# A change to a kernel

A Trainium2 kernel in raw Bass. Each change is traced through the code before it is run; then its result is given, and at the end why.

## The inputs

From the reference program:

~~~python
D_MODEL = 1024
BATCH = 1
SEQ = 256
DEPTH = 2
HEAD_DIM = 64
A_HEADS = 8
A_KV = 2
B_HEADS = 8
B_KV = 2
C_HEADS = 16
D_FF = 2816
GRID_W = 64
Q_BLOCK = 128
WINDOW = 128
NA_KH = 8
NA_KW = 16
ROPE_THETA = 10000.0
EPS = 1e-6
EVEN_IN = (A_HEADS + 2 * A_KV + B_HEADS + 2 * B_KV) * HEAD_DIM
EVEN_OUT = (A_HEADS + B_HEADS) * HEAD_DIM
ODD_IN = 3 * C_HEADS * HEAD_DIM
ODD_OUT = C_HEADS * HEAD_DIM
NEG_INF = -1e30
DEPTH_2 = 1
N_META = 16
BLK = 128
META_BLK = BLK
MLA_HEADS = 6
MLA_Q_RANK = 256
MLA_KV_RANK = 128
MLA_NOPE = 64
MLA_ROPE = 32
MLA_V = 64
DIFF_HEADS = 4
DIFF_QK = 32
DIFF_V = 2 * DIFF_QK
SWA_HEADS = 6
SWA_KV_HEADS = 2
SWA_HD = 64
REL_BUCKETS = 32
REL_MAX_DIST = 128
N_BIAS_HEADS = DIFF_HEADS + SWA_HEADS
D_FF_2 = -(-(8 * D_MODEL) // (3 * 256)) * 256
NEG_INF_2 = -1e30
D_IN = sum(IN_WIDTHS)
IN_OFFSETS = tuple(sum(IN_WIDTHS[:i + 1]) for i in range(len(IN_WIDTHS) - 1))
D_MIX = MLA_HEADS * MLA_V + DIFF_HEADS * DIFF_V + SWA_HEADS * SWA_HD
def setup_inputs(seed=0):
    out = dict(first_inputs(seed))
    for name, value in second_inputs(seed + 1).items():
        if name != "x":
            out[name + "_2"] = value
    return out
def setup_inputs(seed=0):
    import zlib
    import numpy as np
    out = dict(_drawn_inputs(seed))
    spreads = {}
    factors = {'a_q_norm': 5.744,
     'a_k_norm': 6.304,
     'b_sink': 8.0,
     'c_rel_bias': 2.761,
     'attn_norm_2': 3.943,
     'mla_q_norm_2': 8.0,
     'mla_kv_norm_2': 8.0,
     'diff_lambda_2': 64.0,
     'diff_subln_2': 39.177,
     'swa_sinks_2': 43.236,
     'ffn_norm_2': 4.041,
     'final_norm_2': 8.119}
    for name, (base, spread) in spreads.items():
        noise = np.random.default_rng([zlib.crc32(name.encode()), seed]).standard_normal(out[name].shape)
        drawn = base * np.exp(spread * noise) if base else spread * noise
        out[name] = __import__('jax').numpy.asarray(drawn.astype(out[name].dtype))
    for name, factor in factors.items():
        out[name] = (out[name] * factor).astype(out[name].dtype)
    return out
~~~

## The kernel

This version passes the check below. Parts that the changes do not touch are left out, as marked.

~~~python
import math
from contextlib import ExitStack
import numpy as np
import concourse.bass as bass
from concourse import mybir
F32 = mybir.dt.float32
F32R = mybir.dt.float32r
ACT = mybir.ActivationFunctionType
ALU = mybir.AluOpType
AX = mybir.AxisListType
P = 128
D = 1024
SEQ = 256
TT = SEQ // P
KT = D // P
FF = 2816
FT = FF // P
# ... lines 18 to 22 left out
GRID_W = 64
ROWS = SEQ // GRID_W
KH, KW = 8, 16
META = 16
KEYS2 = SEQ + META
KEY_AT = (0, P + META)
META_AT = P
SEEN = (P + META, KEYS2)
# ... lines 31 to 33 left out
N_BIAS = 10
REACH = KEYS2 - 1
NB_DIST = REACH + SEQ + 1
# ... lines 37 to 54 left out
M_DK, M_DV, M_SK, M_SV, M_CKV, M_KR, M_KRR, M_TMP1, M_TMP2, M_V, M_SQ, M_ROT = (
    0, 256, 512, 640, 768, 896, 928, 1056, 1088, 1120, 1504, 1632)
MWORK = 2144
MROWS = 64
# ... lines 59 to 108 left out
def constants():
    parts = constant_parts()
# ... lines 111 to 115 left out
    return (np.concatenate(list(parts.values()) + turned_tables() + latent_tables(), 1).astype(np.float32), onehot.astype(np.float32))
# ... lines 117 to 160 left out
N_PB = 4
ALL_UNITS = EVEN_U + ODD_U + SECOND_U
SECOND_PAIRS = [SECOND_U[i:i + 2] for i in range(0, len(SECOND_U), 2)]
# ... lines 164 to 196 left out
        out += [2 * 416 if kind == "second" and 6 <= i < 10 else BLK for i in range(n)]
    return out
def build(nc, a, out):
    ctx = ExitStack()
    with ctx:
        def sb(name, shape, dt=F32):
            return ctx.enter_context(nc.sbuf_tensor("sb_" + name, shape, dt))
        def sem(name):
            return ctx.enter_context(nc.semaphore(name))
# ... lines 206 to 213 stand in the diff
        work = sb("work", [P, TT, WORK])
        mwork = sb("mwork", [P, MWORK])
        qt = sb("qt", [P, 11, SEQ])
        kt = sb("kt", [P, 10, KEYS2])
        prob = sb("prob", [P, N_PB, TT, KEYS2])
        prob_t = sb("prob_t", [P, 2, 3 * SEQ])
        bias_t = sb("bias_t", [P, N_BT, TT, KEYS2])
        const = sb("const", [P, N_CONST])
        small = sb("small", [P, 640])
        ones = sb("ones", [P, P])[:, :]
        gain_rows = sb("gain_rows", [9 * KT, P])[:, :]
        gain_t = sb("gain_t", [P, 10 * KT])[:, :]
        row6 = sb("row6", [P, SEQ])[:, :]
# ... lines 227 to 230 left out
        axial = sb("axial", [P, 2, TT, HD])
        head_gain = sb("head_gain", [P, 2 * HD])
# ... lines 233 to 237 left out
        dist_dram = nc.dram_tensor("dist_dram", [N_BIAS, 2, NB_DIST], F32, kind="Internal").ap()
        near_dram = nc.dram_tensor("near_dram", [16, GRID_W, 2 * ROWS - 1, GRID_W], F32, kind="Internal").ap()
        far_dram = nc.dram_tensor("far_dram", [N_BIAS, SEQ, KEYS2], F32, kind="Internal").ap()
        gu = ctx.enter_context(nc.psum_tensor("gu", [P, 2, 2, 512], F32))
# ... lines 242 to 268 left out
        def out_pair(kind, pair):
# ... lines 270 to 274 left out
            return act_t[:, at, :]
# ... lines 276 to 327 left out
        proj_ready, head_sums, head_rstd, prep_done = sem("proj_ready"), sem("head_sums"), sem("head_rstd"), sem("prep_done")
        meta_ready, job_done, job_copied = sem("meta_ready"), sem("job_done"), sem("job_copied")
        meta_exchanged = sem("meta_exchanged")
# ... lines 331 to 361 left out
        MIX = {
# ... lines 363 to 384 left out
        def _(sp):
            def load(n, slot, src, width):
# ... lines 387 to 389 left out
                sp.dma_start(dst, src).then_inc(loaded[slot], 16)
            def ffn_loads(n0, gate, up, down):
# ... lines 392 to 397 left out
                def rows(n, slot, f):
                    src = down[bass.ds(f * P, P), :].rearrange("p (k c) -> p k c", k=1)
                    load(n, slot % RING, src, (1, D))
                columns(n0, n0, 0)
                first = 0
                if n0 == 0:
# ... lines 404 to 407 left out
                    first = 1
                with sp.Fori(first, FT // 2 - 2) as i:
# ... lines 410 to 480 left out
        def _(pool):
# ... lines 482 to 486 left out
            def sum_inner_squares():
                acc = sq_acc[:, 1, :]
                pool.wait_ge(inner_squares, 2)
                chain(nc.gpsimd.tensor_tensor(acc, inner_sq[:, 0, :], inner_sq[:, 1, :], ALU.add))
                pool.wait_ge(inner_squares, 3)
                chain(nc.gpsimd.tensor_tensor(acc, acc, inner_sq[:, 2, :], ALU.add))
                pool.wait_ge(inner_squares, 4)
                chain(nc.gpsimd.tensor_tensor(acc, acc, inner_sq[:, 3, :], ALU.add))
                nc.gpsimd.tensor_tensor(acc[:, 0:SEQ], acc[:, 0:SEQ], acc[:, SEQ:2 * SEQ], ALU.add).then_inc(inner_added, 1)
            def power(dst, src, rows=P):
                return nc.gpsimd.tensor_tensor(dst, src, minus_half[0:rows, :].broadcast_to([rows, src.shape[1]]), ALU.pow)
            def norm_rstd(j):
                i, c = INDEX[j], RSTD_COL[j]
                if j == 0:
                    pool.wait_ge(row_squares, TT)
                    chain(nc.gpsimd.tensor_scalar(mean_sq[:, c:c + TT], sq_sum[:, c:c + TT], 1.0 / D, EPS, ALU.mult, ALU.add))
# ... lines 503 to 507 left out
                if j == 7:
# ... lines 509 to 513 left out
                    chain(nc.gpsimd.tensor_scalar(m7, m7, 1.0, EPS, ALU.mult, ALU.add))
# ... lines 515 to 518 left out
            def rows_rstd(done, count, rows, c, sem_out):
                pool.wait_ge(done, count)
                chain(nc.gpsimd.tensor_scalar(mean_sq[0:rows, c:c + 1], sq_sum[0:rows, c:c + 1], 1.0 / D, EPS, ALU.mult, ALU.add))
                power(rstd[0:rows, c:c + 1], mean_sq[0:rows, c:c + 1], rows).then_inc(sem_out, 1)
            def head_norm(count, c0, c1, width, rows=P):
                pool.wait_ge(head_sums, count)
                chain(nc.gpsimd.tensor_scalar(hmean[0:rows, c0:c1], hsum[0:rows, c0:c1], 1.0 / width, EPS, ALU.mult, ALU.add))
                nc.gpsimd.tensor_tensor(hrstd[0:rows, c0:c1], hmean[0:rows, c0:c1],
                                        minus_half[0:rows, :].broadcast_to([rows, c1 - c0]), ALU.pow).then_inc(head_rstd, 1)
            def scale_latents():
# ... lines 529 to 538 left out
                v = mwork[0:MROWS, M_CKV:M_CKV + P]
                nc.gpsimd.tensor_scalar(v, v, hrstd[0:MROWS, 4:5], None, ALU.mult).then_inc(latent_scaled, 1)
            def rope_key(v, cos, sin, tmp1, tmp2, outs, rows):
# ... lines 542 to 545 left out
                return nc.gpsimd.tensor_tensor(outs.rearrange("p (r c) -> p r c", r=4), both(tmp1), both(tmp2), ALU.add)
# ... lines 547 to 565 left out
            def axial_keys():
                pool.wait_ge(tables_ready, 1)
                pool.wait_ge(prep_done, 1)
                pool.wait_ge(proj_ready, 2)
                pool.wait_ge(head_rstd, 1)
                parts = lambda z: z.rearrange("p (h a c) -> p h a c", h=2, a=2)
                for t in range(TT):
# ... lines 573 to 576 left out
                    for c1, c2 in ((0, 16), (16, 0)):
                        ins = nc.gpsimd.tensor_tensor(parts(t2)[:, :, :, c1:c1 + 16], parts(v)[:, :, :, c2:c2 + 16], sn[:, :, :, c1:c1 + 16], ALU.mult)
                    chain(ins)
                    chain(nc.gpsimd.tensor_tensor(t1, t1, t2, ALU.add))
# ... lines 581 to 585 left out
            def query_scales():
# ... lines 587 to 589 left out
                for pair in range(4):
# ... lines 591 to 595 left out
                    chain(nc.gpsimd.tensor_scalar(m, m, 1.0 / HD, EPS, ALU.mult, ALU.add))
                    chain(power(m, m))
                    nc.gpsimd.tensor_tensor(per_token(hrstd), per_token(hmean), both(r_scale), ALU.mult).then_inc(head_rstd, 1)
            def expand_biases():
# ... lines 600 to 602 left out
                for at, key, n in ((KEY_AT[0], 0, P), (KEY_AT[1], P, P), (META_AT, -META, META)):
                    table_at = 0 if at == META_AT else NB_DIST
                    src = bass.AP(dist_dram.tensor, table_at + REACH + key, [[2 * NB_DIST, N_BIAS], [-1, SEQ], [1, n]])
                    pool.dma_start(far_dram[:, :, at:at + n], src).then_inc(expanded, 16)
            def near_table():
                pool.wait_ge(x_updated, 4 * INDEX[2] + 4)
                n_rows = 2 * ROWS - 1
                for r in range(n_rows):
                    src = bass.AP(a["c_rel_bias"].tensor, (KH - ROWS + r) * 31 + KW - 1, [[15 * 31, 16], [-1, GRID_W], [1, GRID_W]])
                    pool.dma_start(near_dram[:, :, r, :], src).then_inc(near_gathered, 16)
                pool.wait_ge(near_gathered, 16 * n_rows)
                halves_of = [near_rows[GRID_W * i:GRID_W * (i + 1)].rearrange("p h r c -> p h (r c)") for i in range(2)]
                for g in range(2):
# ... lines 616 to 623 left out
                    for r in range(0, 4 * n_rows, 2):
                        nc.gpsimd.tensor_tensor(rows[:, r:r + 2], rows[:, r:r + 2], mask, ALU.add).then_inc(near_masked, 1)
# ... lines 626 to 632 left out
            def load_constants():
                pool.dma_start(const[:, P:], a["const"][:, P:N_CONST]).then_inc(consts_loaded, 16)
                for dst, src in [(k_gain, a["a_k_norm"][0]), (sub_gain, a["diff_subln_2"][0]),
                                 (sinks[:, 0:8], a["b_sink"][0]), (sinks[:, 8:14], a["swa_sinks_2"][0]),
                                 (lam_in, a["diff_lambda_2"][0].rearrange("a b -> (a b)"))]:
                    pool.dma_start(dst, src[None, :].broadcast_to([P, src.shape[0]])).then_inc(consts_loaded, 16)
                for dst, src in [(meta_x[0:META, :], a["meta_tokens_2"]), (onehot[:, 0:NB_DIST], a["onehot"][:, 0:NB_DIST]),
                                 (far_mask, a["onehot"][0:N_BIAS, NB_DIST:]), (onehot[:, NB_DIST:], a["rel_bias_2"])]:
                    pool.dma_start(dst, src).then_inc(consts_loaded, 16)
                g = a["mla_q_norm_2"][0].rearrange("(k z c) -> k z c", c=1, z=P)
                for dst, src in [(cq_gain_col[:, 0:1], g[0]), (cq_gain_col[:, 1:2], g[1]),
                                 (ckv_gain_col, a["mla_kv_norm_2"][0].rearrange("(z c) -> z c", c=1))]:
                    pool.dma_start(dst, src).then_inc(consts_loaded, 16)
# ... lines 646 to 664 left out
            def load_biases(b0, n):
                pool.wait_ge(expanded, 16 * 3)
                pool.wait_ge(near_stored, 64)
                for b in range(b0, b0 + n):
                    if b >= N_BT:
                        pool.wait_ge(max_ready, LAST_OF_BIAS[b - N_BT] + 1)
                    for i in range(2):
                        if b < 16:
                            dst = bias_t[GRID_W * i:GRID_W * (i + 1), b % N_BT, :, 0:SEQ]
                            src = bass.AP(near_dram.tensor, (b * GRID_W * (2 * ROWS - 1) + ROWS - 1 - i) * GRID_W,
                                          [[(2 * ROWS - 1) * GRID_W, GRID_W], [-2 * GRID_W, TT], [1, SEQ]])
                        else:
                            dst = bias_t[:, b % N_BT, i, 0:SEEN[i]]
                            head = b - 16 if b < 16 + DIFF_H else DIFF_H + SWA_ORDER[b - 16 - DIFF_H]
                            src = far_dram[head, i * P:(i + 1) * P, 0:SEEN[i]]
                        pool.dma_start(dst, src).then_inc(bias_loaded[b % N_BT], 16)
# ... lines 681 to 683 left out
            for step in PLAN:
# ... lines 685 to 709 left out
                if step[0] == "mix" and step[2] == "second":
# ... lines 711 to 713 left out
                    head_norm(8, 4, 5, 128, MROWS)
# ... lines 715 to 722 left out
            chain(nc.gpsimd.tensor_scalar(mean_sq[:, c + 1:c + 2], last_means[:, 0:1], last_means[:, 1:2], EPS, ALU.add, ALU.add))
            power(rstd[:, c + 1:c + 2], mean_sq[:, c + 1:c + 2]).then_inc(out_rstd, 1)
        @block.scalar
        def _(act):
            def split_hi(n, slot, loads, w=BLK, first=False):
                act.wait_ge(loaded[slot], 16 * loads)
                if not first:
# ... lines 730 to 734 left out
            def norm(j):
# ... lines 736 to 744 left out
                for b in range(4):
                    act.wait_ge(x_updated, 4 * i + b + 1)
                    for k in (2 * b, 2 * b + 1):
                        nc.scalar.activation(act_t[:, k, 0:SEQ], x[:, k, :], ACT.Copy, scale=gain_t[:, g + k:g + k + 1]).then_inc(h_hi, 1)
# ... lines 749 to 762 left out
            def meta_to_hi():
                act.wait_ge(meta_turned, 1)
                src = y[:, 2, 0:KT * META].rearrange("p (k c) -> p k c", k=KT)
                for d in range(2):
                    ins = nc.scalar.activation(meta_v[:, :, d, d, :], src, ACT.Copy)
# ... lines 768 to 818 left out
                        def split(c):
                            split_hi(base + c, (n0 + 3 * b + c) % RING, i + loads_of(n0 + 3 * b + c))
# ... lines 821 to 861 left out
            def copy_probs(un):
                act.wait_ge(probs_turned, un.t + 1)
                if un.u >= SECOND_U[0].u:
                    first = un if un.diff or un.t % 2 == 0 else ALL_UNITS[un.u - 1]
                    act.wait_ge(pv_done, first.t)
# ... lines 867 to 902 left out
            def latent_copy(step):
# ... lines 904 to 921 left out
                else:
                    ins = nc.scalar.activation(mwork[0:MROWS, M_V:M_V + MLA_H * HD], bank[0:MROWS, 0:MLA_H * HD], ACT.Copy)
                ins.then_inc(latent_copied, 1)
            def exchange(c0, w, src):
                nc.scalar.activation(mwork[32:MROWS, c0:c0 + w], src[0:32, :], ACT.Copy)
                return nc.scalar.activation(mwork[0:32, c0:c0 + w], src[32:MROWS, :], ACT.Copy)
            def second_mix(n0):
                t0 = RSTD_COL[7]
                over_rms = [rstd[:, t0 + t:t0 + t + 1] for t in range(TT)]
                used = MIX["second"][4]
                def split(m):
                    split_any(n0 + AHEAD + m)
# ... lines 934 to 936 left out
                exchange(M_DK, 512, y[:, 1, :]).then_inc(meta_exchanged, 1)
# ... lines 938 to 940 left out
                ins.then_inc(proj_ready, 1)
# ... lines 942 to 948 left out
                    nc.scalar.activation(kt[:, c, :], y[:, 2 + c, 0:KEYS2], ACT.Copy).then_inc(k_copied, 1)
                split(6)
                for un in SECOND_PAIRS[0]:
                    exp(un)
                split(7)
                for j, pair in enumerate(SECOND_PAIRS):
                    if j:
                        for un in SECOND_PAIRS[j - 1]:
                            if un.t is not None:
# ... lines 958 to 967 stand in the diff
                        act.wait_ge(block_used, n0 + 12)
                        exchange(M_SK, 256, gu[:, 0, 1, 0:256]).then_inc(meta_exchanged, 1)
                        for t in range(TT):
                            ins = nc.scalar.activation(wcol(t, S_SK, 256), gu[:, 1, 1, t * SEQ:(t + 1) * SEQ], ACT.Copy, scale=over_rms[t])
                        ins.then_inc(proj_ready, 1)
                    if j == 3:
                        act.wait_ge(k_turned, 3)
                        nc.scalar.activation(kt[:, 2, :], gu[:, 1, 1, 0:KEYS2], ACT.Copy).then_inc(k_copied, 1)
                    if j < 4:
                        split(8 + 2 * j)
                    for step in {4: (0, 1, 2), 5: (7, 8), 6: (10, 11, 12)}.get(j, ()):
                        latent_copy(step)
                    if j == 4:
                        split(15)
                    if pair[0].diff:
                        copy_probs(pair[1])
                    else:
# ... lines 985 to 992 left out
                    if j == 1:
                        act.wait_ge(proj_ready, used + 2)
# ... lines 995 to 998 left out
                        act.wait_ge(meta_ready, 2)
                        nc.scalar.activation(mwork[0:MROWS, M_SQ:M_SQ + P], mwork[0:MROWS, M_CKV:M_CKV + P], ACT.Square,
                                             accum_out=hsum[0:MROWS, 4:5]).then_inc(head_sums, 1)
                    if j < 3:
                        split(9 + 2 * j)
                    for step in {4: (3, 5), 5: (9,)}.get(j, ()):
# ... lines 1005 to 1009 left out
            def even_mix(n0):
# ... lines 1011 to 1019 left out
                ins.then_inc(proj_ready, 1)
# ... lines 1021 to 1029 left out
                ins.then_inc(proj_ready, 1)
# ... lines 1031 to 1038 left out
                def split(c):
                    split_any(n0 + AHEAD + 4 + c)
# ... lines 1041 to 1047 left out
                act.wait_ge(proj_ready, 2)
# ... lines 1049 to 1073 left out
            def mix(kind, n0):
# ... lines 1075 to 1084 left out
                for j, (c0, w) in enumerate(groups):
# ... lines 1086 to 1094 left out
                    ins.then_inc(proj_ready, 1)
# ... lines 1096 to 1108 left out
            for at, src in ((6, a["final_norm"]), (7, a["ffn_norm_2"][0]), (8, a["attn_norm_2"][0])):
                act.dma_start(gain_rows[KT * at:KT * (at + 1), :], src.rearrange("(k p) -> k p", p=P)).then_inc(gains_loaded, 16)
# ... lines 1111 to 1127 left out
        def _(dve):
# ... lines 1129 to 1149 left out
            def to_x(version, b, scale):
# ... lines 1151 to 1153 left out
                else:
# ... lines 1155 to 1158 left out
                    src = mixed({2: "even", 5: "odd", 7: "second"}.get(version, "ffn"), b)
                    if version == 7 and b == 0:
                        dve.wait_ge(x_scaled, 2)
                    ins = nc.vector.scalar_tensor_tensor(out=x_bank(b), in0=src, scalar=scale, in1=x_bank(b), op0=ALU.mult, op1=ALU.add)
                ins.then_inc(x_updated, 1)
            def to_lo(j, b):
                i, g = INDEX[j], GAIN_COL[j]
                for k in (2 * b, 2 * b + 1):
                    dve.wait_ge(h_hi, 8 * i + k + 1)
                    nc.vector.scalar_tensor_tensor(out=act_t[:, k, SEQ:], in0=x[:, k, :], scalar=gain_t[:, g + k:g + k + 1],
                                                   in1=act_t[:, k, 0:SEQ].bitcast(F32), op0=ALU.mult, op1=ALU.subtract).then_inc(h_split, 1)
# ... lines 1170 to 1190 left out
            def add_squares(j):
                i, acc = INDEX[j], sq_acc[:, 0, :]
                dve.wait_ge(squares, 4 * i - 2)
                chain(nc.vector.tensor_tensor(acc, x_sq[:, 0, :], x_sq[:, 1, :], ALU.add))
                dve.wait_ge(squares, 4 * i - 1)
                chain(nc.vector.tensor_tensor(acc, acc, x_sq[:, 2, :], ALU.add))
                dve.wait_ge(squares, 4 * i)
                chain(nc.vector.tensor_tensor(acc, acc, x_sq[:, 3, :], ALU.add))
                nc.vector.tensor_tensor(acc[:, 0:SEQ], acc[:, 0:SEQ], acc[:, SEQ:2 * SEQ], ALU.add).then_inc(sums_added, 1)
            def mean_of(j):
                dve.wait_ge(sums_made, INDEX[j])
                c = RSTD_COL[j]
                if j == 7:
                    c6 = RSTD_COL[INNER]
                    nc.vector.tensor_scalar(mean_sq[:, c6:c6 + TT], y[:, 0, 0:TT], 1.0 / D, EPS, ALU.mult, ALU.add)
                    ins = nc.vector.tensor_scalar(mean_sq[:, c:c + TT], y[:, 0, TT:2 * TT], 1.0 / D, None, ALU.mult)
                else:
                    ins = nc.vector.tensor_scalar(mean_sq[:, c:c + TT], y[:, 0, 0:TT], 1.0 / D, EPS, ALU.mult, ALU.add)
# ... lines 1209 to 1221 left out
            def meta_to_lo():
                dve.wait_ge(meta_hi, 1)
                src = y[:, 2, 0:KT * META].rearrange("p (k c) -> p k c", k=KT)
                for d in range(2):
                    ins = nc.vector.tensor_tensor(meta_v[:, :, d, 1 - d, :], src, meta_v[:, :, d, d, :].bitcast(F32), ALU.subtract)
# ... lines 1227 to 1240 left out
            def add_half(tile, b, w):
                dve.wait_ge(half_copied, tile * 2 + (w + 1))
                nc.vector.tensor_tensor(sums[:, b, w, :], gu[:, b, w, 0:SEQ], halves[:, b, w, :], ALU.add).then_inc(gu_summed, 1)
# ... lines 1244 to 1246 left out
            def gate(tile, b):
                dve.wait_ge(tanh_done, tile + 1)
                nc.vector.scalar_tensor_tensor(out=gated[:, b, :], in0=tanhs[:, b, :], scalar=1.0, in1=sums[:, b, 0, :],
                                               op0=ALU.add, op1=ALU.mult).then_inc(gated_ready, 1)
# ... lines 1251 to 1303 left out
            def rope(v, cos, sin, half, outs, tmp1, tmp2):
# ... lines 1305 to 1312 left out
                for i in range(tiles):
                    for o in outs:
                        ins = nc.vector.tensor_tensor(o[:, i], tmp1[:, i], tmp2[:, i], ALU.add)
# ... lines 1316 to 1318 left out
            def head_sums_of(c0, n, s0):
                sums_v = hsum[:, s0:s0 + TT * n].rearrange("p (t h) -> p t h", t=TT)
                nc.vector.tensor_reduce(sums_v, heads_of(c0, n), AX.X, ALU.add).then_inc(head_sums, 1)
# ... lines 1322 to 1327 left out
            def even_groups(n0):
                def split(i):
                    split_any(n0 + AHEAD + i)
# ... lines 1331 to 1338 left out
                def turn_query(c):
# ... lines 1340 to 1348 left out
                    nc.vector.tensor_tensor(qt[:, (c + 4) % 8, :], work[:, 0, E_Q1:E_Q1 + SEQ], work[:, 0, E_Q2:E_Q2 + SEQ],
                                            ALU.add).then_inc(q_ready, 1)
# ... lines 1351 to 1353 left out
                dve.wait_ge(proj_ready, 1)
# ... lines 1355 to 1396 left out
            def turn_rot(i):
# ... lines 1398 to 1403 left out
                nc.vector.tensor_tensor(qt[0:rows, 8 + i, :], tmp[:, 0:SEQ], tmp[:, SEQ:], ALU.add).then_inc(rot_copied, 1)
            def copy_second_probs(j):
                first, un = SECOND_PAIRS[j]
                if un.diff:
                    return
                dve.wait_ge(probs_turned, un.t + 1)
                dve.wait_ge(pv_done, first.t)
                nc.vector.tensor_copy(prob_t[:, un.t % 2, 0:2 * SEQ], y[:, turn_bank(un), :]).then_inc(probs_t_ready, 1)
            def second_mix(n0):
# ... lines 1413 to 1428 stand in the diff
                dve.wait_ge(rows_copied, 1)
                chunk_out(0, n0)
                split(4)
                split(5)
                chunk_out(1, n0)
                split(6)
                for un in SECOND_PAIRS[0]:
                    scores(un)
                for un in SECOND_PAIRS[0]:
# ... lines 1438 to 1483 left out
            def scores(un):
# ... lines 1485 to 1491 left out
                src = gu[:, un.u % 2, 0, :]
                if un.bias is None and not un.mask:
                    chain(nc.vector.tensor_reduce(neg_max[:, b, :], src.rearrange("p (t c) -> p t c", t=TT), AX.X, ALU.max, negate=True))
# ... lines 1495 to 1502 left out
                for t in range(TT):
                    w = width_of(un, t)
                    ins = nc.vector.tensor_tensor_reduce(out=prob[:, b, t, 0:w], in0=src[:, score_cols(un, t)], in1=added[:, t, 0:w], scale=1.0, scalar=-3e38,
                                                         op0=ALU.add, op1=ALU.max, accum_out=neg_max[:, b, t:t + 1])
# ... lines 1507 to 1512 left out
            def normalise(un):
                b = un.u % N_PB
                dve.wait_ge(exp_ready, un.u + 1)
                if un.sink is not None:
                    chain(nc.vector.tensor_tensor(p_sum[:, b, :], p_sum[:, b, :], e_sink[:, b, :], ALU.add))
# ... lines 1518 to 1521 left out
                if un.diff and un.diff[1]:
                    chain(nc.vector.tensor_scalar(p_rcp[:, b, :], p_rcp[:, b, :], lam, None, ALU.mult))
                    for t in range(TT):
                        w = width_of(un, t)
                        ins = nc.vector.scalar_tensor_tensor(out=prob[:, b, t, 0:w], in0=prob[:, b, t, 0:w], scalar=p_rcp[:, b, t:t + 1],
                                                             in1=prob[:, (b - 1) % N_PB, t, 0:w], op0=ALU.mult, op1=ALU.add)
# ... lines 1528 to 1568 left out
            def diff_sums():
# ... lines 1570 to 1574 left out
                nc.vector.tensor_reduce(hsum[:, 8:16].rearrange("p (t h) -> p t h", t=TT), tmp, AX.X, ALU.add).then_inc(head_sums, 1)
# ... lines 1576 to 1590 left out
            def sinks_lambda_distances():
# ... lines 1592 to 1595 left out
                nc.vector.tensor_reduce(lam_s, lam_prod.rearrange("p (a c) -> p a c", a=2), AX.X, ALU.add).then_inc(lam_sums, 1)
                dve.wait_ge(dist_done, 1)
                for c0, c1, bank in ((0, 512, 3), (512, NB_DIST, 1)):
                    nc.vector.tensor_copy(dist_bias[:, 0, c0:c1], y[0:N_BIAS, bank, 0:c1 - c0])
                    ins = nc.vector.tensor_tensor(dist_bias[:, 1, c0:c1], y[0:N_BIAS, bank, 0:c1 - c0], far_mask[:, c0:c1], ALU.add)
                ins.then_inc(dist_ready, 1)
            def finish_lambda():
                dve.wait_ge(lam_exp, 1)
                chain(nc.vector.tensor_tensor(lam, lam_e[:, 1:2], lam_e[:, 0:1], ALU.subtract))
                chain(nc.vector.tensor_scalar(lam, lam, -LAM_INIT, None, ALU.add))
# ... lines 1606 to 1655 left out
        def _(pe):
# ... lines 1657 to 1671 left out
            def column_sums(j):
                pe.wait_ge(sums_added, INDEX[j])
                if j == 7:
                    pe.wait_ge(inner_added, 1)
                for s in range(2 if j == 7 else 1):
                    for t in range(TT):
                        ins = nc.tensor.matmul(y[:, 0, s * TT + t:s * TT + t + 1], sq_acc[:, s, t * P:(t + 1) * P],
                                               ones[:, 0:1], start=True, stop=True)
                ins.then_inc(sums_made, 1)
            def first_tile(n, j):
                i = INDEX[j]
                for k in range(KT):
                    pe.wait_ge(h_split, 8 * i + k + 1)
                    for w in range(2):
# ... lines 1686 to 1689 left out
                        parts = [(w_hi, 2 * SEQ), (w_lo, SEQ)]
                        if k == KT - 1:
                            parts.reverse()
                        for q, (part, width) in enumerate(parts):
                            ins = nc.tensor.matmul(gu[:, 0, w, 0:width], part[:, s, cols], act_t[:, k, 0:width],
# ... lines 1695 to 1697 left out
            def opening_tile():
                for k, w in [(0, 0), (1, 0), (0, 1), (1, 1)] + [(k, w) for k in range(2, KT) for w in range(2)]:
                    pe.wait_ge(h_split, k + 1)
                    pe.wait_ge(hi_done, w + 1)
                    nc.tensor.matmul(gu[:, 0, w, :], w_hi[:, w, k * P:(k + 1) * P], act_t[:, k, :], start=(k == 0), stop=False)
                for w in range(2):
                    pe.wait_ge(lo_done, w + 1)
                    for k in range(KT):
                        ins = nc.tensor.matmul(gu[:, 0, w, 0:SEQ], w_lo[:, w, k * P:(k + 1) * P], act_t[:, k, 0:SEQ], start=False, stop=(k == KT - 1))
                    ins.then_inc(block_used, 1)
            def gate_up(n, slot, tile, b, between=None):
                for w in range(2):
# ... lines 1710 to 1713 left out
                    for k in range(KT):
# ... lines 1715 to 1717 left out
                        parts = [(w_hi, 2 * SEQ), (w_lo, SEQ)]
                        if k == KT - 1:
                            parts.reverse()
                        for i, (part, width) in enumerate(parts):
                            ins = nc.tensor.matmul(gu[:, b, w, 0:width], part[:, s, cols], act_t[:, k, 0:width],
                                                   start=(k == 0 and i == 0), stop=(k == KT - 1 and i == 1))
                    ins.then_inc(block_used, 1)
            def cols_block(n, slot, rhs_hi, rhs_lo, first):
                s = slot % RING
                pe.wait_ge(lo_done, n + 1)
                for b in range(4):
                    for c in range(2):
                        cols = slice((2 * b + c) * P, (2 * b + c + 1) * P)
                        for i, (part, rhs) in enumerate(((w_hi, rhs_hi), (w_hi, rhs_lo), (w_lo, rhs_hi))):
                            ins = nc.tensor.matmul(y[:, b, c * SEQ:(c + 1) * SEQ], part[:, s, cols], rhs,
                                                   start=(first and c == 0 and i == 0), stop=False, skip_group_check=True)
# ... lines 1734 to 1754 left out
            def last_cols(n, parts, order, done, kind="ffn"):
                waited = []
                for f, b in order:
                    rhs_hi, rhs_lo = parts[f]
                    s = (n + f) % RING
                    if f not in waited:
                        done(f)
                        pe.wait_ge(lo_done, n + f + 1)
                        waited.append(f)
                    last = f == len(parts) - 1
# ... lines 1765 to 1773 left out
            def last_rows(n, parts, done):
                for t in range(TT):
                    tok = slice(t * P, (t + 1) * P)
                    for f, (lhs_hi, lhs_lo) in enumerate(parts):
                        s = (n + f) % RING
                        if t == 0:
                            done(f)
                            pe.wait_ge(lo_done, n + f + 1)
                        last = f == len(parts) - 1
# ... lines 1783 to 1788 left out
                for f, (lhs_hi, lhs_lo) in enumerate(parts):
                    s = (n + f) % RING
                    for i, (lhs, part) in enumerate(((lhs_hi, w_hi), (lhs_hi, w_lo), (lhs_lo, w_hi))):
                        ins = nc.tensor.matmul(y[:, 3, :], lhs[:, P:2 * P], part[:, s, 512:1024],
                                               start=False, stop=(f == len(parts) - 1 and i == 2), skip_group_check=True)
# ... lines 1794 to 1810 left out
            def ffn(n0, tile0, j):
                rows = j == 8
                def down(n, slot, tile, b, first=False):
# ... lines 1814 to 1816 left out
                    else:
                        cols_block(n, slot, hid_t[:, b, 0, :], hid_t[:, b, 1, :], first)
# ... lines 1819 to 1832 left out
                if j > 0:
                    column_sums(j)
# ... lines 1835 to 1838 left out
                down(n0 + 4, n0 + 4, tile0, 0, first=True)
# ... lines 1840 to 1852 left out
                parts = [(hid_t[:, h, 0, :], hid_t[:, h, 1, :]) for h in (1, 0, 2)]
                done = lambda f: pe.wait_ge(hidden_split, tile0 + FT - 3 + f + 1)
                if rows:
                    last_rows(n - 3, parts, done)
                else:
                    last_cols(n - 3, parts, [(f, b) for b in range(3) for f in range(2)] + [(2, b) for b in range(3)] + [(f, 3) for f in range(3)], done)
            def project(kind, n0, j):
                _, groups, _, _, g0 = MIX[kind]
                for g, (c0, w) in enumerate(groups):
                    if g >= 2:
                        pe.wait_ge(proj_ready, g0 + g - 1)
                    for q in range(4):
# ... lines 1865 to 1867 left out
                        for kk in range(2):
# ... lines 1869 to 1871 left out
                            for t in range(TT):
                                hi = act_t[:, k, t * P:(t + 1) * P]
                                lo = act_t[:, k, SEQ + t * P:SEQ + (t + 1) * P]
# ... lines 1875 to 1878 left out
                        if (g, q) == (0, 2):
                            column_sums(j)
# ... lines 1881 to 1887 left out
            def second_rows(n0, first, blocks, w, tokens, metas, free=()):
# ... lines 1889 to 1891 left out
                for q in range(blocks):
                    n = n0 + first + q
                    s = n % RING
                    pe.wait_ge(lo_done, n + 1)
                    for kk in range(per):
                        k = per * q + kk
                        if first == 0:
                            pe.wait_ge(h_split, 8 * INDEX[7] + k + 1)
                        for t in range(TT):
                            hi = act_t[:, k, t * P:(t + 1) * P]
                            lo = act_t[:, k, SEQ + t * P:SEQ + (t + 1) * P]
                            dst, fresh = tokens[t]
# ... lines 1904 to 1911 stand in the diff
                        for dst, fresh, c0 in metas:
                            for i, part in enumerate((w_hi, w_lo)):
                                ins = nc.tensor.matmul(dst, both, part[:, s, kk * w + c0:kk * w + c0 + dst.shape[1]],
                                                       start=(fresh and k == 0 and i == 0), stop=(k == KT - 1 and i == 1), skip_group_check=True)
                    ins.then_inc(block_used, 1)
                    yield q
            def second_chunk(c, n0):
                n = n0 + CHUNK_BLOCK[c]
                s = n % RING
                pe.wait_ge(lo_done, n + 1)
                if c == 1:
                    pe.wait_ge(proj_ready, MIX["second"][4] + 1)
# ... lines 1924 to 1930 stand in the diff
                    cols = slice(k * P, (k + 1) * P)
                    hi, lo = act_t[:, k, 0:SEQ], act_t[:, k, SEQ:]
                    for i, (part, rhs) in enumerate(((w_hi, hi), (w_hi, lo), (w_lo, hi))):
                        ins = nc.tensor.matmul(gu[:, CHUNK_BANK[c], 1, 0:SEQ], part[:, s, cols], rhs,
                                               start=(k == 0 and i == 0), stop=(k == KT - 1 and i == 2))
                ins.then_inc(block_used, 1)
            def second_keys(dst, c0, m0):
                for t in range(TT):
                    nc.tensor.transpose(dst[:, KEY_AT[t]:KEY_AT[t] + P], wcol(t, c0), ident)
# ... lines 1940 to 1968 left out
            def second_turn(j):
# ... lines 1970 to 1975 left out
                for t in range(TT):
                    if units[0].diff:
                        src = prob[:, units[0].u % N_PB, t, META_AT:META_AT + META]
                        dst = y[0:META, 1 - turn_bank(units[0]), t * P:(t + 1) * P]
                    else:
                        both = meta_prob[:, META_PROB[units[0].u], :, :, :].rearrange("p h t c -> p (h t c)")
                        src = both[:, t * META:(t + 3) * META]
                        dst = y[0:3 * META, turn_bank(units[t]), 3 * P:4 * P]
                    ins = nc.tensor.transpose(dst, src, ident)
# ... lines 1985 to 2012 left out
            def latent(step):
# ... lines 2014 to 2032 left out
                elif step == 1:
                    ins = second_keys(bank, S_CKV, M_CKV)
# ... lines 2035 to 2053 left out
            def odd_chunk(c, n0):
# ... lines 2055 to 2057 left out
                if c < 2:
                    pe.wait_ge(proj_ready, MIX["odd"][4] + c + 1)
                else:
                    pe.wait_ge(qk_ready, c - 1)
                for k in range(KT):
                    cols = slice(k * P, (k + 1) * P)
                    hi, lo = act_t[:, k, 0:SEQ], act_t[:, k, SEQ:]
# ... lines 2065 to 2127 left out
            def even_rows(n0, g):
                for q in range(2):
# ... lines 2130 to 2132 left out
                    for kk in range(4):
# ... lines 2134 to 2136 left out
                        for t in range(TT):
                            hi = act_t[:, k, t * P:(t + 1) * P]
                            lo = act_t[:, k, SEQ + t * P:SEQ + (t + 1) * P]
# ... lines 2140 to 2144 left out
                        if (g, q, kk) == (0, 1, 1):
                            column_sums(1)
# ... lines 2147 to 2158 left out
            def even_query(c, n0, between=None):
# ... lines 2160 to 2164 left out
                for k in range(KT):
# ... lines 2166 to 2168 left out
                    hi, lo = act_t[:, k, 0:SEQ], act_t[:, k, SEQ:]
# ... lines 2170 to 2195 left out
            def even_mix(n0):
                pair = lambda j: EVEN_U[2 * j:2 * j + 2]
                def scores_of(j):
                    pe.wait_ge(proj_ready, 2)
# ... lines 2200 to 2267 left out
            def second_mix(n0):
                used = MIX["second"][4]
                pe.wait_ge(meta_split, 1)
                for q in second_rows(n0, 0, 4, 512, [(gu[:, 0, t, :], True) for t in range(TT)], [(y[0:MROWS, 1, :], True, 0)]):
# ... lines 2272 to 2277 left out
                        ins = nc.tensor.matmul(y[:, 0, at + t * P:at + (t + 1) * P], rstd[:, c + t:c + t + 1].broadcast_to([P, P]), ident,
                                               start=True, stop=True)
                ins.then_inc(rows_made, 1)
                pe.wait_ge(proj_ready, used + 1)
                pe.wait_ge(meta_ready, 1)
                for c in range(2):
                    second_keys(y[:, 2 + c, :], S_DK + P * c, M_DK + P * c).then_inc(k_turned, 1)
                second_chunk(1, n0)
                second_scores(0)
# ... lines 2287 to 2293 stand in the diff
                        second_values(j - 1)
                    if j < 2:
                        next(latents)
                    if j == 2:
# ... lines 2298 to 2314 stand in the diff
                        next(latents)
                    if j == 1:
                        next(keys)
                    if j == 2:
                        second_chunk(2, n0)
                    if j == 3:
                        second_chunk(4, n0)
                    for step in {4: (3, 4, 5), 5: (9,)}.get(j, ()):
                        latent(step)
# ... lines 2324 to 2385 left out
~~~

## The check

Each version is built for the chip and then run in the instruction-level simulator with its race detector on. The run must end, and the outputs must be finite and agree with the reference within bounds. A version can fail by a data race, a semaphore race, a deadlock, NaN or inf, wrong values, a read of memory that it has not written, or a refusal by the build. The simulator fills memory that was never written with NaN and refuses most reads of bytes that still belong to an earlier tile.

## Change 1, to the kernel above

~~~diff
--- before.py
+++ after.py
@@ -206,8 +206,8 @@
         w_raw = sb("w_raw", [P, RING, BLK])
         w_hi = sb("w_hi", [P, RING, BLK], F32R)
         w_lo = sb("w_lo", [P, RING, BLK], F32R)
+        act_t = sb("act_t", [P, KT, 2 * SEQ], F32R)
         meta_t = sb("meta_t", [P, KT * 4 * META + META], F32R)
-        act_t = sb("act_t", [P, KT, 2 * SEQ], F32R)
         hid_t = sb("hid_t", [P, 3, 2, SEQ], F32R)
         out_t = sb("out_t", [P, 2, 2 * SEQ], F32R)
         x = sb("x", [P, KT, SEQ])
@@ -958,10 +958,10 @@
                                 finish_unit(un)
                     if j == 1:
                         act.wait_ge(block_used, n0 + 10)
-                        exchange(M_CKV, 96, gu[:, 0, 1, 416:512])
+                        exchange(M_CKV, 96, gu[:, 0, 1, 416:512]).then_inc(meta_exchanged, 1)
                         exchange(M_CKV + 96, 64, gu[:, 1, 1, 416:480]).then_inc(meta_exchanged, 1)
-                        act.wait_ge(meta_ready, 2)
                         for t in range(TT):
+                            act.wait_ge(meta_ready, 2 + t)
                             ins = nc.scalar.activation(wcol(t, S_CQ, 416), gu[:, t, 1, 0:416], ACT.Copy, scale=over_rms[t])
                         ins.then_inc(proj_ready, 1)
                     if j == 2:
@@ -1413,16 +1413,15 @@
                 def split(m):
                     split_any(n0 + AHEAD + m)
                 def add_metas(i):
-                    dve.wait_ge(meta_exchanged, i + 1)
-                    parts = [[(M_DK, 512, y[:, 1, :])], [(M_CKV, 96, gu[:, 0, 1, 416:512]), (M_CKV + 96, 64, gu[:, 1, 1, 416:480])],
-                             [(M_SK, 256, gu[:, 0, 1, 0:256])]][i]
-                    for c0, w, src in parts:
+                    parts = [[(1, M_DK, 512, y[:, 1, :])], [(2, M_CKV, 96, gu[:, 0, 1, 416:512]), (3, M_CKV + 96, 64, gu[:, 1, 1, 416:480])],
+                             [(4, M_SK, 256, gu[:, 0, 1, 0:256])]][i]
+                    for done, c0, w, src in parts:
+                        dve.wait_ge(meta_exchanged, done)
                         z = mwork[0:MROWS, c0:c0 + w]
-                        ins = nc.vector.tensor_tensor(z, src[0:MROWS, :], z, ALU.add)
-                    ins.then_inc(meta_ready, 1)
-                for m in range(2):
-                    split(m)
+                        nc.vector.tensor_tensor(z, src[0:MROWS, :], z, ALU.add).then_inc(meta_ready, 1)
+                split(0)
                 mean_of(7)
+                split(1)
                 split(2)
                 add_metas(0)
                 split(3)
@@ -1904,8 +1903,8 @@
                             for i, (lhs, part) in enumerate(((hi, w_hi), (hi, w_lo), (lo, w_hi))):
                                 ins = nc.tensor.matmul(dst, lhs, part[:, s, kk * w:(kk + 1) * w],
                                                        start=(fresh and k == 0 and i == 0), stop=(k == KT - 1 and i == 2), skip_group_check=True)
-                    if first == 0 and q == 3:
-                        column_sums(7)
+                        if first == 0 and k == KT - 2:
+                            column_sums(7)
                     for kk in range(per):
                         k = per * q + kk
                         both = meta_t[:, k * 4 * META:k * 4 * META + MROWS]
@@ -1924,7 +1923,7 @@
                 if c == 2:
                     pe.wait_ge(proj_ready, MIX["second"][4] + 3)
                 if c == 3:
-                    pe.wait_ge(meta_ready, 3)
+                    pe.wait_ge(meta_ready, 4)
                 if c == 4:
                     pe.wait_ge(k_copied, 3)
                 for k in range(KT):
@@ -2287,7 +2286,7 @@
                 latents = second_rows(n0, 6, 4, 416, [(gu[:, t, 1, 0:416], True) for t in range(TT)],
                                       [(gu[0:MROWS, 0, 1, 416:512], False, 256), (gu[0:MROWS, 1, 1, 416:480], False, 352)], [(chunk_ready, 2)])
                 keys = second_rows(n0, 10, 2, 256, [(gu[:, 1, 1, t * SEQ:(t + 1) * SEQ], t == 0) for t in range(TT)],
-                                   [(gu[0:MROWS, 0, 1, 0:256], True, 0)], [(proj_ready, used + 2), (meta_ready, 2)])
+                                   [(gu[0:MROWS, 0, 1, 0:256], True, 0)], [(proj_ready, used + 2), (meta_ready, 3)])
                 next(latents)
                 for j in range(len(SECOND_PAIRS)):
                     if j:
@@ -2298,17 +2297,17 @@
                         next(keys)
                     if j == 3:
                         pe.wait_ge(proj_ready, used + 3)
-                        pe.wait_ge(meta_ready, 3)
+                        pe.wait_ge(meta_ready, 4)
                         pe.wait_ge(chunk_ready, 3)
                         second_keys(gu[:, 1, 1, :], S_SK, M_SK).then_inc(k_turned, 1)
                         second_chunk(3, n0)
-                    for step in {4: (0, 1, 2), 5: (6, 7), 6: (10, 11)}.get(j, ()):
+                    for step in {4: (0, 1), 5: (6, 7), 6: (10, 11)}.get(j, ()):
                         latent(step)
                     if j == 7:
                         half_block(n0 + IN2_BLOCKS, "second", 2, (0, 1))
                     if j + 1 < len(SECOND_PAIRS):
                         second_scores(j + 1)
-                    for step in {5: (8,), 6: (12,)}.get(j, ()):
+                    for step in {4: (2,), 5: (8,), 6: (12,)}.get(j, ()):
                         latent(step)
                     second_turn(j)
                     if j == 0:
~~~

### Trace

1. Hunks in order.
- H1: `act_t` is allocated before `meta_t`; only SBUF addresses move.
- H2 (ScalarE, j == 1): the first `exchange` now also increments `meta_exchanged`. The wait on `meta_ready` moves into the t loop as 2 + t. Banks `gu[:, 0, 1]` and `gu[:, 1, 1]`.
- H3 (VectorE): `add_metas` waits on `meta_exchanged` per part (1; 2, 3; 4) and increments `meta_ready` per part. `mean_of(7)` moves ahead of `split(1)`.
- H4 (TensorE): `column_sums(7)` moves from after the kk loop of q == 3 to the end of k == 6. It writes `y[:, 0, 0:4]` and increments `sums_made`.
- H5: `second_chunk(3)` waits `meta_ready` 4.
- H6: the `keys` free wait becomes `meta_ready` 3.
- H7: the j == 3 wait becomes `meta_ready` 4. `latent(2)` moves after `second_scores(5)`.

2. H1. Sizes are unchanged and both tensors are 4-byte, so alignment holds. The read `meta_t[:, k * 4 * META:k * 4 * META + MROWS]` for k = 7 covers columns 448 to 512 of 528, inside the tensor. No printed access runs past either tensor into its neighbour.

3. New counts. `meta_exchanged`: 1 after DK, 2 after the 96 columns from bank `gu[:, 0, 1]`, 3 after the 64 columns from `gu[:, 1, 1]`, 4 after SK. All increments come from ScalarE. `meta_ready`: 1 after the DK add, 2 after the add to `M_CKV` 768:864, 3 after the add to 864:928, 4 after the SK add. Before the change 2 meant both latent adds and 3 meant SK. Every wait on `meta_ready` must be checked against the new meaning. The printed waits are TensorE's 1, the `keys` free wait, `second_chunk(3)`, the j == 3 wait, the ScalarE t loop, and the ScalarE wait before the Square.

4. Does the first `exchange`'s increment cover both of its activations? It sits on the second activation, which writes `mwork[0:32]`; the first writes `mwork[32:64]`. The Trainium skill, "PSUM — Partial Sum Buffer", states that the ScalarE queue is strict FIFO and that an increment attached to an engine instruction fires at its completion. The add with done = 2 therefore follows the pair, in the same form as the DK exchange.

5. PSUM banks at j == 1. After `meta_exchanged` = 2, VectorE reads `gu[0:64, 0, 1, 416:512]` while ScalarE runs the second exchange on `gu[:, 1, 1, 416:480]`. `gu` is [P, 2, 2, 512] fp32, so these are banks 1 and 3: no collision. The t = 0 copy reads bank 1 after `meta_ready` ≥ 2, when VectorE has finished with bank 1. It may overlap VectorE's read of bank 3, which waits for done = 3, after the ScalarE exchange there. The t = 1 copy reads bank 3 after `meta_ready` ≥ 3. Each bank has one engine at a time.

6. TensorE waits. `keys` overwrites banks 1 and 3 after `(meta_ready, 3)` and `(proj_ready, used + 2)`, so both adds and both copies are done. The j == 3 transposes read `M_SK` after value 4, the SK add. `second_chunk(3)` waits 4 as well. The wait for 1 still means the DK add. All four TensorE waits match the new counts.

7. The unchanged ScalarE wait. At j == 1, later in the trip:
`act.wait_ge(meta_ready, 2)` then `nc.scalar.activation(mwork[0:MROWS, M_SQ:M_SQ + P], mwork[0:MROWS, M_CKV:M_CKV + P], ACT.Square, ...)`.
The read covers columns 768:896. The second add writes 864:928, so columns 864:896 are final only at `meta_ready` = 3. Is a wait for 2 now too weak? Taken alone it is. But earlier in the same j == 1 trip, ScalarE has executed `act.wait_ge(meta_ready, 2 + t)` with t = 1, a wait for 3, ahead of the second copy. It then executes `act.wait_ge(proj_ready, used + 2)`, and that count is raised by the completion of that very copy. The Square thus starts after the copy, which started after the second add completed. The weak wait is redundant, and the read is ordered.

8. Other readers of the latent columns. GpSimd's `scale_latents` rewrites `mwork[0:MROWS, M_CKV:M_CKV + P]` using `hrstd[:, 4:5]`, which comes from `head_norm(8, 4, 5, 128, MROWS)`, waiting on `head_sums` from the Square. That chain sits behind step 7. The waits in front of the GpSimd rope on `M_KR` (896:928) and in `scale_latents` are in lines left out; a wait there on `meta_ready` 2 or 3 is not shown either way.

9. Can different increments meet a wait? `meta_ready` is raised only by VectorE, in queue order, and `meta_exchanged` only by ScalarE. Value 4 of `meta_exchanged` needs `block_used` ≥ n0 + 12, which needs the `keys` matmuls, which need `meta_ready` 3. The two adds of one call write disjoint columns, 768:864 and 864:928, so no same-engine hazard arises.

10. Deadlock through `mean_of(7)`. It waits `sums_made` ≥ INDEX[7], which TensorE raises in `column_sums(7)`. The old condition `q == 3` with KT = 8 and 4 blocks gives per = 2, so k = 6 is q = 3, kk = 0. TensorE then needs `lo_done` ≥ n0 + 4, meaning block n0 + 3 is split. VectorE's `split(m)` handles block n0 + AHEAD + m. In the passing code TensorE reached q = 3 with only `split(0)` and `split(1)` before `mean_of(7)`, so n0 + 3 ≤ n0 + AHEAD + 1 and AHEAD ≥ 2. The new order needs n0 + 3 ≤ n0 + AHEAD, so AHEAD ≥ 3. With AHEAD = 2, VectorE would wait on TensorE and TensorE on `split(1)`. AHEAD is defined in lines left out. The printed `down(n0 + 4, ...)` and the ScalarE splits that begin at index 6 do not fix its value. The printed lines show no cycle.

11. Does delaying `split(1)` hold anything that `column_sums(7)` needs? It waits `sums_added` ≥ INDEX[7] and `inner_added` ≥ 1, and k ≤ 6 waits on `h_split`; none of these is raised by `split`, and their producers did not move. Its matmuls use `start=True` on `y[:, 0]`, a different bank from the open groups in `gu[:, 0, t]` and `y[0:64, 1]`, so no written-bits are cleared. VectorE reads `y[:, 0, 0:4]` while TensorE writes other banks for k = 7. The next write to `y[:, 0]` uses `rstd`, which descends from `mean_of(7)`.

12. `latent(2)` after `second_scores(5)`. The order 0, 1, 2, then 3, 4, 5 on TensorE is kept. ScalarE still runs `latent_copy` 0, 1, 2 at the start of its j == 4 trip. `latent_copy(2)` now waits behind `second_scores(5)`. A cycle needs those scores to wait on ScalarE work after `latent_copy(2)`. At j == 5, step 8 already has this placement with `latent_copy(8)` at the start of the trip, which shows the shape is usable, but the waits of `second_scores` and `latent` are left out. The score banks `gu[:, u % 2, 0]` are free once VectorE's `scores` of pair 4 has read them, which precedes this point.

13. Weighing. The renumbering of both semaphores is consistent at every printed wait. The riskiest access is the Square's read of `mwork` 864:896 under a wait for 2, closed by `act.wait_ge(meta_ready, 2 + t)` at t = 1 together with `act.wait_ge(proj_ready, used + 2)`. Open points are AHEAD in step 10, unseen GpSimd waits in step 8 and the waits in step 12, none shown to fail. The forecast is a pass.

Verdict before the run: it passes the check (chance of passing: 66 in 100).

### Result

The version passed the check.

## Why change 1 passed

A near version failed with a data race:

~~~text
PsumBankConflict: PSUM bank conflict (core 0): DVE READ(gu) and the earlier Activation READ(gu) both use PSUM bank 1, partitions 0-31, and nothing orders them: the earlier instruction is Activation instruction #959 and engine DVE is only synchronized with Activation instructions through #958.
Prior Instruction I-2250 : ACT Activation out=[dt.float32@sb_work_set+768:[[7744, 128], [1, 416]]] in=[dt.float32@gu_set+512:[[2048, 128], [1, 416]], 0, dt.float32@sb_small_set+60:[[640, 128], [1, 1]], 0] func=ActivationFunctionType.Copy 
[cut]
~~~

From that version to this one (the hunks that bear on the fault; 3 others are left out):

~~~diff
--- before.py
+++ after.py
@@ -959,15 +959,16 @@
                     if j == 1:
                         act.wait_ge(block_used, n0 + 10)
-                        exchange(M_CKV, 96, gu[:, 0, 1, 416:512])
+                        exchange(M_CKV, 96, gu[:, 0, 1, 416:512]).then_inc(meta_exchanged, 1)
                         exchange(M_CKV + 96, 64, gu[:, 1, 1, 416:480]).then_inc(meta_exchanged, 1)
                         for t in range(TT):
+                            act.wait_ge(meta_ready, 2 + t)
                             ins = nc.scalar.activation(wcol(t, S_CQ, 416), gu[:, t, 1, 0:416], ACT.Copy, scale=over_rms[t])
                         ins.then_inc(proj_ready, 1)
                     if j == 2:
                         act.wait_ge(block_used, n0 + 12)
+                        exchange(M_SK, 256, gu[:, 0, 1, 0:256]).then_inc(meta_exchanged, 1)
                         for t in range(TT):
                             ins = nc.scalar.activation(wcol(t, S_SK, 256), gu[:, 1, 1, t * SEQ:(t + 1) * SEQ], ACT.Copy, scale=over_rms[t])
                         ins.then_inc(proj_ready, 1)
-                        exchange(M_SK, 256, gu[:, 0, 1, 0:256]).then_inc(meta_exchanged, 1)
                     if j == 3:
                         act.wait_ge(k_turned, 3)
@@ -1413,11 +1414,10 @@
                     split_any(n0 + AHEAD + m)
                 def add_metas(i):
-                    dve.wait_ge(meta_exchanged, i + 1)
-                    parts = [[(M_DK, 512, y[:, 1, :])], [(M_CKV, 96, gu[:, 0, 1, 416:512]), (M_CKV + 96, 64, gu[:, 1, 1, 416:480])],
-                             [(M_SK, 256, gu[:, 0, 1, 0:256])]][i]
-                    for c0, w, src in parts:
+                    parts = [[(1, M_DK, 512, y[:, 1, :])], [(2, M_CKV, 96, gu[:, 0, 1, 416:512]), (3, M_CKV + 96, 64, gu[:, 1, 1, 416:480])],
+                             [(4, M_SK, 256, gu[:, 0, 1, 0:256])]][i]
+                    for done, c0, w, src in parts:
+                        dve.wait_ge(meta_exchanged, done)
                         z = mwork[0:MROWS, c0:c0 + w]
-                        ins = nc.vector.tensor_tensor(z, src[0:MROWS, :], z, ALU.add)
-                    ins.then_inc(meta_ready, 1)
+                        nc.vector.tensor_tensor(z, src[0:MROWS, :], z, ALU.add).then_inc(meta_ready, 1)
                 split(0)
                 mean_of(7)
~~~

The weak place is PSUM bank 1, `gu[:, 0, 1]`, at j == 1. ScalarE copies columns 0:416 and VectorE's add reads 416:512. The Trainium skill, "PSUM — Partial Sum Buffer", states the rule: two engines on one bank and quadrant collide, reads against reads and disjoint columns included. The message applies the same rule.

The near version has no wait between the exchanges and the copies. Its message names the copy from `gu_set+512`, 416 wide, which is t = 0, as instruction #959. VectorE is synchronized only through #958, likely the last exchange, which raises `meta_exchanged`. The VectorE instruction is cut from the message; it is likely the add of `gu[:, 0, 1, 416:512]`, released by that increment while the copy runs.

Before the change, `act.wait_ge(meta_ready, 2)` held both copies behind both adds. Now `act.wait_ge(meta_ready, 2 + t)` does so bank by bank. Each add increments `meta_ready`: 2 ends VectorE's read of bank 1 and 3 ends its read of `gu[:, 1, 1]`. In the other direction, `dve.wait_ge(meta_exchanged, done)` with 2 and 3 keeps each add behind ScalarE's exchange on that bank. The wait for 3 also orders the later Square of `mwork` 768:896, whose own wait stayed at 2. The version was not run on a chip.

The trace in hindsight. Step 5 decided it: it put each bank's readers in order, and the message confirms its bank 1. Step 13 ranked the Square's read above the bank conflict, though the same wait closes both.

Step 4 rested on an inference: the cited page gives ScalarE a strict FIFO queue, and completion order of the two activations was drawn from that. Steps 8, 10, 11 and 12 rested on left-out lines: the GpSimd waits, `AHEAD`, the body of `split_any`, and the waits of `second_scores` and `latent`. The pass settles, for the simulator, that these hold no deadlock and no detected race; it gives no value for `AHEAD`.

To carry over. When a wait ahead of a ScalarE read of PSUM is split, moved or dropped, list the VectorE reads of the same bank and quadrant, disjoint columns included, and find the count that orders each pair. When a semaphore gains increments, recount the unchanged waits on it as well as the edited ones.
